# A change to a kernel

A Trainium2 kernel in Tile. Each change is traced through the code before it is run; then its result is given, and at the end why.

## The inputs

From the reference program:

~~~python
D_MODEL = 1024
BATCH = 1
SEQ = 256
DEPTH = 1
D_POOL = D_MODEL // 2
POOL_WINDOWS = (2, 4, 8, 16)
N_POOL_GROUPS = len(POOL_WINDOWS)
POOL_GROUP_DIM = D_POOL // N_POOL_GROUPS
V_HEAD_DIM = 64
N_HEADS = (D_MODEL // 2) // V_HEAD_DIM
D_ATTN = N_HEADS * V_HEAD_DIM
D_MIX = D_POOL + D_ATTN
QK_NOPE_DIM = 64
QK_ROPE_DIM = 32
QK_DIM = QK_NOPE_DIM + QK_ROPE_DIM
Q_LORA_RANK = D_MODEL // 4
KV_LORA_RANK = D_MODEL // 8
ROPE_THETA = 10000.0
Q_BLOCK = 128
D_IN_PROJ = D_POOL + Q_LORA_RANK + KV_LORA_RANK + QK_ROPE_DIM
N_EXPERTS = 32
TOP_K = 4
D_EXPERT = D_MODEL
SWIGLU_ALPHA = 1.702
SWIGLU_LIMIT = 7.0
MOE_BLOCK = 128
RMS_EPS = 1e-6
HEAD_DIM = 64
N_HEADS_2 = D_MODEL // HEAD_DIM
ML_HEADS = N_HEADS_2 // 4
FOX_HEADS = (N_HEADS_2 - ML_HEADS) // 2
MOBA_HEADS = N_HEADS_2 - ML_HEADS - FOX_HEADS
FOX_W = FOX_HEADS * HEAD_DIM
ML_W = ML_HEADS * HEAD_DIM
MOBA_W = MOBA_HEADS * HEAD_DIM
ML_CHUNK = 64
ML_CONV = 4
MOBA_BLOCK = 256
MOBA_TOPK = 3
ALIBI_MAX = 8.0
def setup_inputs(seed=0):
    out = dict(first_inputs(seed))
    for name, value in second_inputs(seed + 1).items():
        if name != "x":
            out[name + "_2"] = value
    return out
def setup_inputs(seed=0):
    import zlib
    import numpy as np
    out = dict(_drawn_inputs(seed))
    spreads = {}
    factors = {'b_gate_up': 8.0,
     'b_down': 8.0,
     'b_ada_2': 5.238,
     'norm1_g_2': 8.0,
     'norm2_g_2': 8.0,
     'fox_f_bias_2': 8.0,
     'fox_q_g_2': 8.0,
     'fox_k_g_2': 8.0,
     'ml_conv_b_2': 64.0,
     'ml_i_bias_2': 64.0,
     'ml_f_bias_2': 8.0,
     'ml_h_g_2': 53.041,
     'moba_q_g_2': 8.0,
     'moba_k_g_2': 8.0}
    for name, (base, spread) in spreads.items():
        noise = np.random.default_rng([zlib.crc32(name.encode()), seed]).standard_normal(out[name].shape)
        drawn = base * np.exp(spread * noise) if base else spread * noise
        out[name] = __import__('jax').numpy.asarray(drawn.astype(out[name].dtype))
    for name, factor in factors.items():
        out[name] = (out[name] * factor).astype(out[name].dtype)
    return out
~~~

## The kernel

This version passes the check below. Parts that the changes do not touch are left out, as marked.

~~~python
import math
from contextlib import contextmanager
import numpy as np
import concourse.bass as bass
import concourse.tile as tile
from concourse import mybir
from concourse._compat import with_exitstack
F32 = mybir.dt.float32
F32R = mybir.dt.float32r
BF = mybir.dt.bfloat16
I32 = mybir.dt.int32
U32 = mybir.dt.uint32
AF = mybir.ActivationFunctionType
OP = mybir.AluOpType
AX = mybir.AxisListType
PSUM = bass.MemoryType.PSUM
P = 128
T = 256
NT = 2
D = 1024
KD = 8
E = 32
CAP = 64
GRP = 4
OVF = 20
NH = 8
FOX, ML, MOBA = 6, 4, 6
FF = 2816
EPS = 1e-6
NEG = -1.0e30
MAGIC = 12582912.0
TWO_PI = 2.0 * math.pi
RING_W = 2048
KEPT = (0, 1, 2, 3, 4, 5, 8)
SPL = (6, 7, 12)
BIG = (10, 11)
YAT = 9
EXTRA = (14, 15, 16, 17, 18, 19)
VECS = (("g_attn_norm", 8), ("g_q_a", 2), ("g_kv_a", 1), ("g_out_pool", 4), ("g_out_attn", 4), ("g_ffn_norm", 8),
        ("norm1_g_2", 8), ("norm2_g_2", 8), ("ml_conv_w_2", 16), ("ml_conv_b_2", 4), ("c_2", 8), ("ml_h_g_2", 2),
        ("b_ada_2", 48), ("fox_q_g_2", 1), ("fox_k_g_2", 1), ("moba_q_g_2", 1), ("moba_k_g_2", 1),
        ("g_final", 8), ("pool_scale", 4), ("b_pool", 4))
ROWS = ("b_router", "fox_f_bias_2", "ml_i_bias_2", "ml_f_bias_2")
COLS = {}
NVEC = 0
for _n, _c in VECS:
    COLS[_n] = NVEC
    NVEC += _c
def pack(inputs):
    arrays = {k: np.ascontiguousarray(v) for k, v in inputs.items()}
    cols = []
    for name, n in VECS:
        v = arrays.pop(name).reshape(-1)
        if v.size == 64:
            v = np.concatenate([v, v])
        cols.append(v.reshape(n, P).T)
    rows = np.concatenate([arrays.pop(name).reshape(1, -1) for name in ROWS], axis=1)
    cols.append(np.repeat(rows, P, axis=0))
    cols.append(np.ascontiguousarray(arrays.pop("positions").reshape(NT, P).T).view(np.float32))
    arrays["vecs"] = np.ascontiguousarray(np.concatenate(cols, axis=1))
    arrays["w_router"] = np.ascontiguousarray(arrays["w_router"].reshape(KD, P, E).transpose(1, 0, 2))
    bias = arrays["b_gate_up"].reshape(E, 2, 2, 512).transpose(2, 0, 1, 3)
    arrays["bias"] = np.ascontiguousarray(np.repeat(bias[:, None], 2, axis=1).reshape(P, 2, 512))
    def block(name, k, nk, o, n):
        w = arrays[name]
        w = w.reshape(-1, P, w.shape[-1])
        return w[k:k + nk, :, o:o + n].transpose(1, 0, 2)
    moe = np.empty((E, 6, P, 2 * RING_W), np.float32)
    wg, wd = arrays["w_gate_up"].reshape(E, 4, 2, P, 2 * D), arrays["w_down"].reshape(E, 2, 4, P, D)
    moe[:, :4] = wg.transpose(0, 1, 3, 2, 4).reshape(E, 4, P, 4 * D)
    moe[:, 4:] = wd.transpose(0, 1, 3, 2, 4).reshape(E, 2, P, 4 * D)
    rest = [block(*src).reshape(-1) for _, src in specs() if len(src) == 5 and src[0] != "moe"]
    for name in {src[0] for _, src in specs() if len(src) == 5 and src[0] != "moe"} | {"w_gate_up", "w_down"}:
        arrays.pop(name, None)
    arrays["moe"] = moe
    arrays["rest"] = np.concatenate(rest)
    return arrays
def specs():
    out = []
    def add(key, *src):
        out.append((key, src))
    for k, n in W_R:
        add(("w_r", k), "w_in", k, n, 512, 416)
    for k in range(0, KD, 4):
        add(("w_u", k), "w_in", k, 4, 0, 512)
    add("w_q_b", "w_q_b", 0, 2, 0, 768)
    add("w_kv_b", "w_kv_b", 0, 1, 0, 1024)
    nada = [0]
    def ada(n):
        for i in range(nada[0], nada[0] + n):
            o, m, k, j = ADA[i]
            add(("ada", i), "w_ada_2", k, j, o, m)
        nada[0] += n
    for g in HEAD:
        if g == "pool":
            add("w_pool", "w_pool", 0, 4, 0, P)
        elif g == "ada":
            ada(1)
        elif g < 2:
            add(("w_op", g), "w_out", 0, 4, g * 512, 512)
        else:
            add(("w_out", g), "w_out", g, 2, 0, 1024)
    def dn(e):
        n = 2 if e == E - 1 else 4
        for k in range(0, KD, n):
            add(("dn", e, k), "moe", e, 4 + k // 4, k % 4, n)
    for e in range(E):
        for k in range(0, KD, 2):
            add(("gu", e, k), "moe", e, k // 2, 0, 2)
            if (e, k) == BD_AT:
                add(("bd",), "b_down")
        if e and e != OVF + 1:
            dn(e - 1)
        if e in (OVF, E - 1):
            dn(e)
    off = {"fq": (0, 384), "fk": (384, 384), "fv": (768, 390), "mqk": (1158, 512), "mv": (1670, 256),
           "mo": (1926, 264), "bq": (2190, 384), "bk": (2574, 384), "bv": (2958, 384)}
    for g in PROJ:
        if isinstance(g, int):
            ada(g)
            continue
        h = int(g[-1])
        add((g[:-1], h), "w_in_2", 4 * h, 4, *off[g[:-1]])
    for k in range(0, KD, 2):
        add(("wo2", k), "w_out_2", k, 2, 0, 1024)
    ada(4)
    for b in range(FF // 256):
        add(("fg", b), "w_gate_up_2", 0, KD, b * 256, 256)
        add(("fu", b), "w_gate_up_2", 0, KD, FF + b * 256, 256)
        add(("fd", b), "w_down_2", 2 * b, 2, 0, 1024)
    return out
RS = -1.0 / 8192
PROJ = ('fv0', 3, 'fv1', 'mo0', 1, 'mo1', 1, 'fq0', 1, 'fq1', 'fk0', 'fk1', 1, 'mqk0', 1, 2, 'mqk1', 'mv0', 1, 'mv1',
        'bq0', 1, 'bq1', 'bk0', 'bk1', 'bv0', 'bv1')
ADA = [(0, 2048, k, 1) for k in range(8)] + [(2048, 2048, k, 1) for k in range(8)] + [
    (4096, 1024, k, 2) for k in range(0, 8, 2)] + [(5120, 1024, k, 2) for k in range(0, 8, 2)]
HEAD = ('ada', 'ada', 'ada', 'pool', 'ada', 'ada', 'ada', 'ada', 'ada', 0, 1, 4, 6)
W_R = ((0, 2), (2, 2), (4, 4))
WARM = (14, 24)
BD_AT = (1, 6)
MODE = "ddddpppp" "pppppppp" "ddpp" "pppp"
GRPS = (0, 8, 16, 20, 24)
STEPS = (3, 2, 0, 0)
ASTEP = 2
QSTEP = (0, 1)
ADAT = (10, 11, 13, 15, 15, 15, 16, 17, 18, 20, 20, 20, 20)
F1 = 2
HT = 3
W1 = (2, 0, 1, 1, 1, 1, 0, 0, 0)
W2 = (1, 1, 1, 1, 1, 1, 2, 2, 1, 1, 2, 1)
W3 = (2, 1, 2, 0, 1, 2, 2, 1, 2)
LAST = ('gu', 31, 4)
SCAT_AT, TURN_AT = 1, 5
class Net:
    def __init__(self, ctx, tc, a, out):
        self.tc, self.nc, self.a, self.out = tc, tc.nc, a, out
        self.const = ctx.enter_context(tc.tile_pool(name="const", bufs=1))
        self.ringp = ctx.enter_context(tc.tile_pool(name="ring", bufs=1))
        self.uid = 0
        self.space = [None] * 7
        self.phase(F32, 0, 1, 2, 3, 4, 6)
        self.phase(F32R, 5)
        self.slots, self.held_by = sorted(KEPT + SPL + (YAT,)), {}
        self.kept = set(KEPT)
        self.turn = {"s": 0, "b": 0, "c": 0}
        self.ps = ctx.enter_context(tc.tile_pool(name="ps", bufs=4, space=PSUM))
        self.loads, self.tiles = [], {}
        self.issued = 0
    @contextmanager
    def ordered(self, *engines):
        bb = self.nc.cur_bb.bb
        n = len(bb.instructions)
        yield
        last = {}
        info = mybir.DependencyInfo(mybir.DependencyClass.NoSync, mybir.DependencyReason.DATA)
        for i in bb.instructions[n:]:
            if i.engine in engines:
                if i.engine in last:
                    self.tc.add_manual_dep(i, last[i.engine], info, reason="ordered")
                last[i.engine] = i.name
    def nm(self, s):
        self.uid += 1
        return f"{s}_{self.uid}"
    def tl(self, pool, shape, tag, bufs=1, dt=F32):
        return pool.tile(shape, dt, name=self.nm(tag), tag=tag, bufs=bufs)
    def acc(self):
        return self.ps.tile([P, 512], F32, name=self.nm("acc"), tag="acc", bufs=4)
    def tr(self):
        return self.ps.tile([P, 512], F32, name=self.nm("tr"), tag="tr", bufs=4)
    def plan(self, key, src, shape):
        self.loads.append((key, src, shape))
    def pick(self, n):
        free = [g for g in self.slots if self.issued < self.last or g in self.kept]
        if n == 1:
            return free[:1]
        for i, g in enumerate(free):
            if g ^ 1 in free[:i]:
                return [g & ~1, g | 1]
        return []
    def granule(self, g, n=1):
        return self.space[g // 2][:, g % 2 * RING_W:(g % 2 + n) * RING_W]
    def pump(self, upto=None):
        while self.issued < (upto or len(self.loads)):
            key, src, shape = self.loads[self.issued]
            n = 1
            for s in shape[1:]:
                n *= s
            got = self.pick(1 if n <= RING_W else 2)
            if not got:
                return
            for g in got:
                self.slots.remove(g)
            self.held_by[key] = got
            v = self.granule(got[0], len(got))[:shape[0], :n]
            if len(shape) == 3:
                v = v.rearrange("p (a b) -> p a b", a=shape[1])
            self.tc.keep_in_program_order(self.nc.sync.dma_start(v, src))
            self.tiles[key] = v
            self.issued += 1
    def phase(self, dt, *which):
        for i in which:
            self.space[i] = self.ringp.tile([P, RING_W * (1 if i == 6 else 2)], dt, name=self.nm("ring"), tag=f"ring{i}", bufs=1)
    def next_of(self, tag, dt=F32R):
        i = self.turn[tag]
        self.turn[tag] = i + 1
        if tag == "c":
            return self.ringp.tile([P, RING_W], dt, name=self.nm("cols"), tag=f"cols{i % 2}", bufs=1)
        return self.granule((SPL if tag == "s" else BIG)[i % (3 if tag == "s" else 2)])
    def big(self, shape, dt, tag="b"):
        n = 1
        for d in shape[1:]:
            n *= d
        t = self.next_of(tag, dt)[:shape[0], :n]
        return t.rearrange("p (a b) -> p a b", a=shape[1])
    def deepen(self, ep):
        self.phase(F32, 5)
        self.space += [ep.tile([P, 2 * RING_W], F32, name=f"extra{i}") for i in range(len(EXTRA) // 2)]
        self.slots += EXTRA + BIG
        self.pump()
    def chunk(self, key):
        return self.tiles[key]
    def release(self, key):
        self.slots += self.held_by.pop(key)
        self.pump()
    def table(self, i):
        nc = self.nc
        return nc.scalar.add_instruction(mybir.InstLoadActFuncSet(name=nc.get_next_instruction_name(),
                                                                  act_func_set_id=i, ins=[], outs=[]))
    def vcol(self, name, i=0, n=1):
        o = COLS[name] + i
        return self.vt[:, o:o + n]
    def mm(self, out, l, r, start, stop):
        self.nc.tensor.matmul(out, lhsT=l, rhs=r, start=start, stop=stop, skip_group_check=True)
    def mm3(self, out, l, r, start, stop):
        self.mm(out, l[0], r[0], start, False)
        self.mm(out, l[1], r[0], False, False)
        self.mm(out, l[0], r[1], False, stop)
    def pair(self, tag="s"):
        return self.next_of(tag)
# ... lines 260 to 273 left out
    def halves(self, w, t, pool=None):
        n = 1
        for d in w.shape[1:]:
            n *= d
        if pool is None:
            hi, lo = t[:, :n], t[:, RING_W // 2:RING_W // 2 + n]
        else:
            hi, lo = (self.tl(pool, [P, 1024], t, 3, F32R)[:, :n] for t in ("wh", "wl"))
        if len(w.shape) == 3:
            hi, lo = (t.rearrange("p (a b) -> p a b", a=w.shape[1]) for t in (hi, lo))
        return hi, lo
# ... lines 285 to 314 left out
    def meansq(self, dst, src, n, scratch):
        self.nc.scalar.activation(scratch, src, AF.Square, bias=0.0, scale=1.0 / math.sqrt(n), accum_out=dst)
    def warm(self, n):
        p = self.tr()
        for i in range(n):
            self.nc.tensor.transpose(p[:, :P], self.ident, self.ident)
    def rows_T(self, src, nk, k0, tt, hi, lo):
        nc = self.nc
        for g in range(0, nk, 4):
            p = self.tr()
            for j in range(4):
                nc.tensor.transpose(p[:, j * P:(j + 1) * P], src[:, (g + j) * P:(g + j + 1) * P], self.ident)
            t = p.rearrange("p (a b) -> p a b", a=4)
            dh, dl = (d[:, k0 + g:k0 + g + 4, tt * P:(tt + 1) * P] for d in (hi, lo))
            nc.scalar.copy(dh, t)
            nc.vector.tensor_tensor(dl, t, dh, op=OP.subtract)
    def plan_loads(self):
        a, at = self.a, 0
# ... lines 333 to 351 left out
    def constants(self):
        nc, a, c = self.nc, self.a, self.const
        self.eps = c.tile([P, 1], F32, name="eps")
        nc.vector.memset(self.eps, EPS)
        self.table(6)
        self.x = c.tile([P, NT, D], F32, name="x")
# ... lines 358 to 361 left out
        self.vt = c.tile([P, NVEC + 46 + NT], F32, name="vt")
# ... lines 363 to 365 left out
        self.ident = c.tile([P, P], F32, name="ident")
# ... lines 367 to 369 left out
    def constants2(self, hp):
        nc, a, c = self.nc, self.a, self.const
        self.dist = ji = c.tile([P, T], F32, name="ji")
# ... lines 373 to 375 left out
        self.tri = c.tile([P, P], F32, name="tri")
        nc.vector.tensor_scalar(self.tri, ji[:, :P], 0.0, None, op0=OP.is_ge)
        self.stri = c.tile([P, P], F32, name="stri")
        nc.vector.tensor_scalar(self.stri, ji[:, :P], 0.0, None, op0=OP.is_gt)
        self.ones = c.tile([P, P], F32, name="ones")
        nc.vector.memset(self.ones, 1.0)
        self.mask = c.tile([P, T], F32, name="mask")
# ... lines 383 to 385 left out
        self.iota_e = c.tile([P, E], F32, name="iota_e")
        nc.gpsimd.iota(self.iota_e, pattern=[[1, E]], base=0, channel_multiplier=0, allow_small_or_imprecise_dtypes=True)
        self.iota_c = c.tile([P, CAP], F32, name="iota_c")
# ... lines 389 to 391 left out
        self.bgu = c.tile([P, 2, 512], F32R, name="bgu")
        self.selb = c.tile([P, 2, E], F32, name="selb")
    def constants3(self):
        nc = self.nc
        nc.gpsimd.tensor_tensor(self.wrt, self.wrt, self.vcol("g_ffn_norm", 0, KD)[:, :, None].to_broadcast([P, KD, E]),
                                op=OP.mult)
        nc.gpsimd.memset(self.selb, 0.0)
        for q in range(4):
            r = slice(32 * q, 32 * q + 32)
            nc.gpsimd.tensor_copy(self.selb[r, q // 2, :], self.ident[r, r])
# ... lines 402 to 499 left out
    def head(self):
        nc, c = self.nc, self.const
        tl = self.tl
        with self.tc.tile_pool(name="hp", bufs=1, reuse_waits="tile") as hp:
# ... lines 504 to 508 left out
            ET = mybir.EngineType
# ... lines 510 to 524 left out
            H = lambda k, tt: (Hh[:, k, tt * P:(tt + 1) * P], Hl[:, k, tt * P:(tt + 1) * P])
# ... lines 526 to 605 left out
            def scores(h, p):
                self.mm(p[:, 0:P], qT[:, h, 0:P], kT[:, h, 0:P], True, True)
                self.mm(p[:, P:384], qT[:, h, P:T], kT[:, h, :], True, True)
            def finish(h, p, r):
                i = h // 2
                ya = tl(hp, [P, NT, P], "ya", 2)
                nc.vector.tensor_tensor(ya.rearrange("p t (h d) -> p t h d", h=2), p, r, op=OP.mult)
                late.append((i, ya))
            def flush():
                while late:
                    i, ya = late.pop()
                    q = self.tr()
                    for tt in range(NT):
                        nc.tensor.transpose(q[:, tt * P:(tt + 1) * P], ya[:, tt, :], self.ident)
                    nc.scalar.copy(Mh[:, 4 + i, :], q[:, :T])
                    nc.vector.tensor_tensor(Ml[:, 4 + i, :], q[:, :T], Mh[:, 4 + i, :], op=OP.subtract)
                    for tt in range(NT):
                        self.meansq(mq[:, tt, i:i + 1], ya[:, tt, :], 512, scr[:, tt * P:(tt + 1) * P])
            def wsplit(k, n):
                if k < 4:
                    return self.split(self.chunk(("w_op", n))[:, k:k + 2, :], hp, self.vcol("g_out_pool", k, 2))
                w = self.chunk(("w_out", k))[:, :, n * 512:(n + 1) * 512]
                return self.split(w, hp, self.vcol("g_out_attn", k - 4, 2))
            def wmm(p, w, k, tt, k0):
                for j in range(2):
                    l = (Mh[:, k + j, tt * P:(tt + 1) * P], Ml[:, k + j, tt * P:(tt + 1) * P])
                    self.mm3(p, l, (w[0][:, j], w[1][:, j]), k + j == k0, k + j == k0 + 3)
            def wadd(p, r, tt, n):
                d = self.x[:, tt, n * 512:(n + 1) * 512]
                nc.vector.scalar_tensor_tensor(d, p, r[:, tt:tt + 1], d, op0=OP.mult, op1=OP.add)
            def inv(ms, tag):
                r = self.rsqrt_act(hp, ms, tag, NT)
                nc.vector.tensor_scalar(r, r, -0.5, None, op0=OP.mult)
                return r
# ... lines 640 to 750 left out
    def ada_setup(self):
        nc, c = self.nc, self.const
        self.cs = c.tile([P, KD], F32, name="cs")
        v = self.vcol("c_2", 0, KD)
        nc.scalar.activation(self.cs, v, AF.Exp, bias=0.0, scale=-1.0)
        nc.vector.tensor_scalar(self.cs, self.cs, 1.0, None, op0=OP.add)
        nc.vector.reciprocal(self.cs, self.cs)
        nc.vector.tensor_tensor(self.cs, self.cs, v, op=OP.mult)
        self.mod = c.tile([P, 48], F32, name="mod")
        self.adan, self.aacc = 0, None
        self.mr = c.tile([P, 512], F32, name="mr")
# ... lines 762 to 801 left out
    def ada_to(self, n):
        self.ada_step(n - self.adan)
    def ada_finish(self, o, m):
        nc = self.nc
        n = m // 512
        p = self.tr()
        for i in range(4):
            nc.tensor.transpose(p[:, i * P:(i + 1) * P], self.mr[:, i * P:(i + 1) * P], self.ident)
        p = p.rearrange("p (i j x) -> p i j x", i=4, j=4)[:, :, :, 0]
        c = o // P
        d = self.mod[:, c:c + 4 * n].rearrange("p (j i) -> p i j", i=4)
        nc.vector.tensor_tensor(d, p[:, :, :n], self.vcol("b_ada_2", c, 4 * n).rearrange("p (j i) -> p i j", i=4), op=OP.add)
        if n < 4:
            nc.vector.tensor_tensor(d, p[:, :, n:], d, op=OP.add)
    def late_constants(self):
        nc, c = self.nc, self.const
        self.ada_finish(0, 2048)
        self.A1 = c.tile([P, KD], F32, name="A1")
        nc.vector.scalar_tensor_tensor(self.A1, self.mod[:, 8:16], 1.0, self.vcol("norm1_g_2", 0, KD), op0=OP.add,
                                       op1=OP.mult)
        self.qg = c.tile([P, 2], F32, name="qg")
        for i, n in enumerate(("fox", "moba")):
            nc.vector.scalar_tensor_tensor(self.qg[:, i:i + 1], self.vcol(n + "_q_g_2"), 0.125 * RS * RS,
                                           self.vcol(n + "_k_g_2"), op0=OP.mult, op1=OP.mult)
    def rowbc(self, dst, colsl, scale=1.0):
        nc = self.nc
        for n in range(2):
            p = self.tr()
            for j in range(4):
                k = n * 4 + j
                self.mm(p[:, j * P:(j + 1) * P], colsl[:, k:k + 1].to_broadcast([P, P]), self.ident, True, True)
            nc.scalar.activation(dst[:, n * 512:(n + 1) * 512], p, AF.Copy, scale=scale)
    def route_tiles(self, hp):
        tl = self.tl
        self.rt = [tl(self.const, [P, NT, n], t) for n, t in ((E, "lg"), (8, "v8"))]
        self.rt += [tl(hp, [P, NT, 8], "i8", 1, U32), tl(hp, [P, NT, 8], "if8")]
        self.hs = tl(hp, [P, NT, 2], "hs")
        self.hT = [tl(hp, [P, 4, T], "hT")]
        for t, n in (("msf", 1), ("raf", 1), ("rbf", 1), ("rao", NT), ("rbo", NT)):
            tl(hp, [P, n], t, 2)
    def route_setup(self, hp):
        c, tl = self.const, self.tl
        self.hh = self.big([P, NT, D], F32R, "c")
        self.hl = self.big([P, NT, D], F32R, "c")
        self.hT.append(tl(hp, [P, 1024], "wh", 3).rearrange("p (a b) -> p a b", a=4))
        self.lp = self.tr()
        self.G, self.rk, self.sel = (c.tile([P, NT, E], F32, name=n) for n in ("G", "rk", "sel"))
        self.rf = c.tile([P, NT], F32, name="rf")
# ... lines 850 to 863 left out
    def route_split(self, tt, n):
        nc = self.nc
        sl = slice(n * 512, (n + 1) * 512)
        x = self.x[:, tt, sl]
        hi = nc.scalar.copy(self.hh[:, tt, sl], x)
        lo = nc.vector.tensor_tensor(self.hl[:, tt, sl], x, self.hh[:, tt, sl], op=OP.subtract)
        if n:
            self.tc.keep_in_program_order(hi)
            self.tc.keep_in_program_order(lo)
# ... lines 873 to 902 left out
        nv = self.tl(mp, [P, NT], "nv")
        gs = self.tl(mp, [P, NT], "gs")
        keep = self.tc.keep_in_program_order
        keep(nc.vector.tensor_scalar(nv, v8[:, :, 0], -1.0, None, op0=OP.mult))
        for tt in range(NT):
            keep(nc.scalar.activation(ex[:, tt, :], lg[:, tt, :], AF.Exp, bias=nv[:, tt:tt + 1], scale=1.0))
        for tt in range(NT):
            keep(nc.vector.scalar_tensor_tensor(ex[:, tt, :], ex[:, tt, :], 1.0, sel[:, tt, :], op0=OP.mult, op1=OP.mult,
                                                accum_out=gs[:, tt:tt + 1]))
        nc.vector.reciprocal(gs, gs)
        for tt in range(NT):
            nc.vector.tensor_scalar(self.G[:, tt, :], ex[:, tt, :], gs[:, tt:tt + 1], None, op0=OP.mult)
    def counts(self, mp):
        nc = self.nc
        p = self.tr()
        for tt in range(NT):
            self.mm(p[:, 0:E], self.ones, self.sel[:, tt, :], tt == 0, tt == 1)
        cm = self.tl(mp, [P, 1], "cm")
        nc.vector.tensor_reduce(out=cm, in_=p[:, 0:E], axis=AX.X, op=OP.max)
        self.cmax = mp.tile([P, 1], I32, name="cmax")
        nc.vector.tensor_copy(self.cmax, cm)
        self.cnt = mp.tile([P, E], I32, name="cnt")
        nc.vector.tensor_copy(self.cnt, p[:, 0:E])
        self.Go = mp.tile([P, NT, E], F32, name="Go")
        nc.vector.scalar_tensor_tensor(self.Go, self.rk, float(CAP) + 0.5, self.G, op0=OP.is_gt, op1=OP.mult)
    def moe(self):
        nc, c, tl = self.nc, self.const, self.tl
        with self.tc.tile_pool(name="mp", bufs=1, reuse_waits="tile") as mp, \
                self.tc.tile_pool(name="ep", bufs=1, side="right", reuse_waits="tile") as ep:
            self.deepen(ep)
            xg, ST, pend = {}, {}, {}
            PM, PD = {}, {}
            acts, turned = {}, {}
            def select(g):
                e0 = g * GRP
                Pm = tl(mp, [P, NT, GRP, CAP], "Pm", 1, F32R)
                for tt in range(NT):
                    nc.vector.tensor_tensor(Pm[:, tt], self.rk[:, tt, e0:e0 + GRP][:, :, None].to_broadcast([P, GRP, CAP]),
                                            self.iota_c[:, None, :].to_broadcast([P, GRP, CAP]), op=OP.is_equal)
                PM[g] = Pm
                PD[g] = tl(mp, [P, NT, GRP, 2, CAP], "gF", 1)
                for tt in range(NT):
                    for s in range(2):
                        nc.gpsimd.tensor_copy(PD[g][:, tt, :, s], Pm[:, tt])
            def scale(g):
                rg = tl(mp, [P, 512], "rg")[:, :GRP * CAP]
                p = self.tr()
                for tt in range(NT):
                    self.mm(p[:, :256], self.rf[:, tt:tt + 1].to_broadcast([P, P]),
                            PM[g][:, tt].rearrange("p a b -> p (a b)").bitcast(F32), tt == 0, tt == 1)
                nc.scalar.copy(rg, p[:, :256])
                return rg
            def part(g, p, k, i):
                src = (self.hh, self.hl)[i]
                for j in range(2):
                    for tt in range(NT):
                        self.mm(p[:, j * 256:(j + 1) * 256], src[:, tt, (k + j) * P:(k + j + 1) * P],
                                PM[g][:, tt].rearrange("p a b -> p (a b)"), i + j + tt == 0, i == 1 and tt == 1)
            def evac(g, p, k, rg):
                x = tl(mp, [P, 2, GRP * CAP], "xg", 4)
                for j in range(2):
                    nc.vector.scalar_tensor_tensor(x[:, j, :], p[:, j * 256:(j + 1) * 256], self.vcol("g_ffn_norm", k + j), rg,
                                                   op0=OP.mult, op1=OP.mult)
                xg[g, k] = x
            def gather(g, rg, k):
                p = self.tr()
                part(g, p, k, 0)
                part(g, p, k, 1)
                evac(g, p, k, rg)
            def gather_first():
                select(0)
                self.route_split(1, 1)
                ps = [self.tr(), self.tr(), self.acc(), self.acc()]
                for k in range(0, KD, 2):
                    part(0, ps[k // 2], k, 0)
                rg = scale(0)
                for k in range(0, KD, 2):
                    part(0, ps[k // 2], k, 1)
                    evac(0, ps[k // 2], k, rg)
                self.gate_values(mp)
            def scat_T(g):
                s_ = tl(mp, [P, GRP, T], "ST", 1, F32R)
                Pd = PD.pop(g)
                for e in range(0, GRP, 2):
                    p = self.tr()
                    for j in range(2):
                        for tt in range(NT):
                            nc.tensor.transpose(p[:, j * T + tt * P:j * T + (tt + 1) * P],
                                                Pd[:, tt, e + j].rearrange("p a b -> p (a b)"), self.ident)
                    nc.vector.tensor_copy(s_[:, e:e + 2, :], p.rearrange("p (a b) -> p a b", a=2))
                ST[g] = s_
            def gate_up(e, rg, hooks):
                g, i = divmod(e, GRP)
                pg, pu = self.acc(), self.acc()
                sb = tl(mp, [P, 2, CAP], "sb", 2, F32R)
                nc.gpsimd.tensor_copy(sb, self.selb[:, :, e:e + 1].to_broadcast([P, 2, CAP]))
                for h, d in enumerate((pg, pu)):
                    self.mm(d, sb.rearrange("p a b -> p (a b)"), self.bgu[:, h, :], True, False)
                for k in range(KD):
                    w = self.chunk(("gu", e, k - k % 2))[:, k % 2]
                    for d, o in ((pg, 0), (pu, 1024)):
                        for s in range(2):
                            nc.tensor.matmul(d[64 * s:64 * s + 64, :], lhsT=xg[g, k - k % 2][:, k % 2, i * CAP:(i + 1) * CAP],
                                             rhs=w[:, o + s * 512:o + (s + 1) * 512], start=False, stop=k == KD - 1,
                                             skip_group_check=True)
                    if k % 2:
                        self.release(("gu", e, k - 1))
                    if rg is not None and k % 2:
                        gather(g + 1, rg, k - 1)
                    if k in hooks:
                        hooks[k]()
                acts[e] = self.swiglu(mp, pg, pu)
            def turn(e):
                act = acts.pop(e)
                p = self.tr()
                for j in range(4):
                    nc.tensor.transpose(p[:, j * P:(j + 1) * P], act[:, j * P:(j + 1) * P], self.ident)
                aT = turned[e] = tl(mp, [P, 4, P], "aT", 1)
                nc.scalar.activation(aT.rearrange("p a b -> p (a b)"), p, AF.Copy, scale=0.5)
                if e == E - 1:
                    self.tc.keep_in_program_order(self.table(6))
            def down(e):
                aT = turned.pop(e)
                pd = self.tr()
                n = 2 if e == E - 1 else 4
                for k in range(KD):
                    w = self.chunk(("dn", e, k - k % n))
                    for s in range(2):
                        nc.tensor.matmul(pd[64 * s:64 * s + 64, :], lhsT=aT[:, k % 4, (k // 4) * 64:(k // 4) * 64 + 64],
                                         rhs=w[:, k % n, s * 512:(s + 1) * 512], start=k == 0, stop=k == KD - 1,
                                         skip_group_check=True)
                    if k % n == n - 1:
                        self.release(("dn", e, k + 1 - n))
                yh, yl = tl(mp, [P, 512], "ys", 1, F32R), tl(mp, [P, 512], "yl", 1, F32R)
                i = nc.scalar.copy(yh, pd)
                j = nc.vector.tensor_tensor(yl, pd, yh, op=OP.subtract)
                if e == E - 1:
                    keep = self.tc.keep_in_program_order
                    keep(i)
                    keep(j)
                    self.phase(F32R, 3, 5, 6)
                    w = self.chunk(("fv", 0))
                    self.pre = [(w[:, 2 * q:2 * q + 2, :], *self.halves(w[:, 2 * q:2 * q + 2, :], self.pair("bs"[q])))
                                for q in range(2)]
                    for w, hi, lo in self.pre:
                        keep(nc.scalar.copy(hi, w))
                pend[e] = yh, yl
            def scatter(e):
                g, i = divmod(e, GRP)
                ys = pend.pop(e)
                for tt in range(NT):
                    for s in range(2):
                        p = self.tr()
                        for j in range(2):
                            ins = nc.tensor.matmul(p, lhsT=ST[g][64 * s:64 * s + 64, i, tt * P:(tt + 1) * P],
                                                   rhs=ys[j][64 * s:64 * s + 64, :], start=j == 0, stop=j == 1)
                            self.tc.keep_in_program_order(ins)
                        d = self.x[:, tt, s * 512:(s + 1) * 512]
                        ins = nc.vector.scalar_tensor_tensor(d, p, self.G[:, tt, e:e + 1], d, op0=OP.mult, op1=OP.add)
                        if e == E - 1:
                            self.tc.keep_in_program_order(ins)
            def b_down():
                GT = tl(mp, [E, T], "Pm")
                p = self.tr()
                for tt in range(NT):
                    nc.tensor.transpose(p[:E, tt * P:(tt + 1) * P], self.G[:, tt, :], self.ident)
                nc.vector.tensor_copy(GT, p[:E, :T])
                for tt in range(NT):
                    for n in range(2):
                        p = self.tr()
                        i = nc.tensor.matmul(p, lhsT=GT[:, tt * P:(tt + 1) * P], rhs=self.chunk(("bd",))[:, n * 512:(n + 1) * 512], start=True,
                                             stop=True)
                        self.tc.keep_in_program_order(i)
                        d = self.x[:, tt, n * 512:(n + 1) * 512]
                        nc.vector.tensor_tensor(d, p, d, op=OP.add)
                self.release(("bd",))
            gather_first()
            rg = None
            for e in range(E):
                hooks = {}
                if e - 2 in pend:
                    hooks[SCAT_AT] = lambda e=e: scatter(e - 2)
                if e - 1 in acts:
                    hooks[TURN_AT] = lambda e=e: turn(e - 1)
                gate_up(e, rg, hooks)
                rg = None
                if e - 1 in turned:
                    down(e - 1)
                if e == 0:
                    self.counts(mp)
                    self.late_constants()
                if e % GRP == 1 and e // GRP not in ST:
                    scat_T(e // GRP)
                if e == 1:
                    b_down()
                if e % GRP == GRP - 2 and e // GRP + 1 < E // GRP:
                    select(e // GRP + 1)
                    rg = scale(e // GRP + 1)
                if e in (OVF, E - 1):
                    turn(e)
                    scatter(e - 1)
                    if e // GRP not in ST:
                        scat_T(e // GRP)
                    down(e)
                if e == OVF:
                    scatter(e)
                    self.overflow(mp)
                if e == E - 3:
                    self.gF = tl(mp, [P, D], "gF")
                    self.rowbc(self.gF, self.vcol("g_final", 0, KD))
            self.y = self.granule(YAT).rearrange("p (a b) -> p a b", a=NT)
            self.s = self.const.tile([P, NT, 4], F32, name="sz")
            scr = tl(mp, [P, D], "gc", 1, BF)
            def sums(tt, h):
                x, y, s = self.x, self.y, self.s[:, tt]
                sl = slice(h * 512, (h + 1) * 512)
                (nc.vector if tt else nc.gpsimd).tensor_tensor(y[:, tt, sl], x[:, tt, sl], self.gF[:, sl], op=OP.mult)
                if tt and h:
                    nc.vector.tensor_tensor_reduce(out=scr[:, sl], in0=x[:, tt, sl], in1=x[:, tt, sl], scale=1.0 / D,
                                                   scalar=0.0, op0=OP.mult, op1=OP.add, accum_out=s[:, h:h + 1])
                else:
                    self.meansq(s[:, h:h + 1], x[:, tt, sl], D, scr[:, sl])
                self.meansq(s[:, 2 + h:3 + h], y[:, tt, sl], D, scr[:, sl])
            scatter(E - 1)
            for tt in range(NT):
                for h in range(2):
                    sums(tt, h)
    def swiglu(self, mp, pg, pu):
        nc = self.nc
        gc = mp.tile([P, 512], F32, name=self.nm("gc"), tag="gc", bufs=1)
        sg = mp.tile([P, 512], F32, name=self.nm("sg"), tag="sg", bufs=1)
        uc = mp.tile([P, 512], F32, name=self.nm("uc"), tag="uc", bufs=1)
        nc.vector.tensor_scalar(gc, pg, 7.0, None, op0=OP.min)
        nc.scalar.activation(sg, gc, AF.Tanh, scale=0.851)
        nc.vector.tensor_scalar(uc, pu, 7.0, -7.0, op0=OP.min, op1=OP.max)
        nc.vector.scalar_tensor_tensor(uc, uc, 1.0, gc, op0=OP.add, op1=OP.mult)
        nc.vector.scalar_tensor_tensor(sg, sg, 1.0, uc, op0=OP.add, op1=OP.mult)
        return sg
    def overflow(self, mp):
        nc, tc, a = self.nc, self.tc, self.a
        wm = a["moe"]
        bg = a["b_gate_up"].rearrange("l e n -> (l e) n")
        def piece(src):
            w = mp.tile([P, 512], F32, name=self.nm("ow"), tag="Pm", bufs=1)
            nc.sync.dma_start(w, src)
            return w
        def expert(e, tt, hT):
            pd = [self.acc(), self.acc()]
            for n in range(2):
                ps = [self.acc(), self.acc()]
                for k in range(KD):
                    for i in range(2):
                        c = i * 1024 + n * 512
                        o = k % 2 * 2048 + c
                        w = piece(wm[bass.ds(e, 1), k // 2, :, o:o + 512].rearrange("o p n -> p (o n)"))
                        self.mm(ps[i], hT[:, k, :], w, k == 0, k == KD - 1)
                gu = []
                for i in range(2):
                    c = i * 1024 + n * 512
                    b = mp.tile([P, 512], F32, name=self.nm("ob"), tag=("rg", "ys")[i], bufs=1)
                    nc.sync.dma_start(b, bg[bass.ds(e, 1), c:c + 512].to_broadcast([P, 512]))
                    nc.vector.tensor_tensor(b, ps[i], b, op=OP.add)
                    gu.append(b)
                act = self.swiglu(mp, gu[0], gu[1])
                p = self.tr()
                for j in range(4):
                    nc.tensor.transpose(p[:, j * P:(j + 1) * P], act[:, j * P:(j + 1) * P], self.ident)
                aT = mp.tile([P, 4, P], F32, name=self.nm("oT"), tag="aT", bufs=1)
                nc.scalar.activation(aT.rearrange("p a b -> p (a b)"), p, AF.Copy, scale=0.5)
                for k in range(4):
                    for i in range(2):
                        c = k * 1024 + i * 512
                        w = piece(wm[bass.ds(e, 1), 4 + n, :, c:c + 512].rearrange("o p n -> p (o n)"))
                        self.mm(pd[i], aT[:, k, :], w, n + k == 0, n == 1 and k == 3)
            for i in range(2):
                d = self.x[:, tt, i * 512:(i + 1) * 512]
                nc.vector.scalar_tensor_tensor(d, pd[i], self.Go[:, tt, bass.ds(e, 1)], d, op0=OP.mult, op1=OP.add)
        m = nc.values_load(self.cmax[0:1, 0:1], min_val=0, max_val=T)
        with tc.If(m > CAP):
            for tt in range(NT):
                hT = self.tl(mp, [P, KD, P], "gF", 1)
                for g in range(0, KD, 4):
                    h = self.tl(mp, [P, 512], "ys", 1)
                    sl = slice(g * P, g * P + 512)
                    nc.vector.tensor_tensor(h, self.hh[:, tt, sl], self.hl[:, tt, sl], op=OP.add)
                    nc.vector.tensor_scalar(h, h, self.rf[:, tt:tt + 1], None, op0=OP.mult)
                    p = self.tr()
                    for j in range(4):
                        nc.tensor.transpose(p[:, j * P:(j + 1) * P], h[:, j * P:(j + 1) * P], self.ident)
                    nc.vector.tensor_tensor(hT[:, g:g + 4, :], p.rearrange("p (a b) -> p a b", a=4),
                                            self.vcol("g_ffn_norm", g, 4)[:, :, None].to_broadcast([P, 4, P]), op=OP.mult)
                with tc.For_i(0, E, 1) as e:
                    n = nc.values_load(self.cnt[0:1, bass.ds(e, 1)], min_val=0, max_val=T)
                    with tc.If(n > CAP):
                        expert(e, tt, hT)
    def rsqrt_neg2(self, pool, v, n, tag):
        nc = self.nc
        r = self.tl(pool, [P, n], "ra" + tag)
        t = self.tl(pool, [P, n], "rb" + tag)
        nc.scalar.activation(r, v, AF.Ln, bias=0.0, scale=1.0)
        nc.scalar.activation(r, r, AF.Exp, bias=0.0, scale=-0.5)
        nc.vector.tensor_tensor(t, r, r, op=OP.mult)
        nc.vector.tensor_tensor(t, t, v, op=OP.mult)
        nc.vector.scalar_tensor_tensor(t, t, 3.0, r, op0=OP.subtract, op1=OP.mult)
        return t
    def row_scale(self, bp, r):
        nc = self.nc
        p = self.tr()
        for tt in range(NT):
            i = nc.tensor.matmul(p[:, tt * P:(tt + 1) * P], lhsT=r[:, tt:tt + 1].to_broadcast([P, P]), rhs=self.ident,
                                 start=True, stop=True)
            self.tc.keep_in_program_order(i)
        t = self.tl(bp, [P, T], "rw")
        nc.scalar.activation(t, p[:, :T], AF.Copy, scale=-0.5)
        return t
    def columns(self, x):
        ps = []
        for k in range(0, KD, 2):
            p = self.acc().rearrange("p (a b) -> p a b", a=2)
            for j in range(2):
                for tt in range(NT):
                    self.nc.tensor.transpose(p[:, j, tt * P:(tt + 1) * P], x[:, tt, (k + j) * P:(k + j + 1) * P], self.ident)
            ps.append(p)
        return ps
    def modulate(self, bp, ps, Xh, Xl, A, sh, r, then=None):
        nc = self.nc
        for k in range(0, KD, 2):
            t = self.tl(bp, [P, 2, T], "ht", 2)
            for j in range(2):
                c = k + j
                nc.vector.scalar_tensor_tensor(t[:, j], ps[k // 2][:, j], A[:, c:c + 1], r, op0=OP.mult, op1=OP.mult)
                nc.scalar.activation(Xh[:, c, :], t[:, j], AF.Identity, bias=sh[:, c:c + 1], scale=1.0)
                nc.vector.scalar_tensor_tensor(Xl[:, c, :], t[:, j], sh[:, c:c + 1], Xh[:, c, :], op0=OP.add, op1=OP.subtract)
            if then and k == 0:
                then()
    def block2(self):
        nc, x, tl = self.nc, self.x, self.tl
        with self.tc.tile_pool(name="bp", bufs=1, reuse_waits="tile") as bp:
            s, y = self.s, self.y
            v = tl(bp, [P, NT, 2], "vz")
            self.adat = iter(ADAT + (20,) * 20)
            self.g1 = []
            ps = self.columns(y)
            self.ada_to(next(self.adat))
            nc.vector.tensor_tensor(v, s[:, :, 0:4:2], s[:, :, 1:4:2], op=OP.add)
            nc.vector.tensor_scalar(v[:, :, 0], v[:, :, 0], EPS, None, op0=OP.add)
            nc.vector.scalar_tensor_tensor(v[:, :, 1], v[:, :, 0], EPS, v[:, :, 1], op0=OP.mult, op1=OP.add)
            r = self.rsqrt_neg2(bp, v.rearrange("p a b -> p (a b)"), 2 * NT, "z").rearrange("p (a b) -> p a b", a=NT)
            low = lambda w, hi, lo: self.tc.keep_in_program_order(nc.vector.tensor_tensor(lo, w, hi, op=OP.subtract))
            low(*self.pre[0])
            rw = self.row_scale(bp, r[:, :, 1])
            self.ada_to(next(self.adat))
            r1 = tl(bp, [P, NT], "r1")
            nc.vector.tensor_scalar(r1, r[:, :, 0], -0.5, None, op0=OP.mult)
            Xh = self.big([P, KD, T], F32R, "c")
            Xl = self.big([P, KD, T], F32R, "c")
            self.modulate(bp, ps, Xh, Xl, self.A1, self.mod[:, 0:8], rw, lambda: low(*self.pre[1]))
            self.pre = [t[1:] for t in self.pre]
            def rescale():
                for tt in range(NT):
                    i = nc.scalar.activation(x[:, tt, :], y[:, tt, :], AF.Copy, scale=r1[:, tt:tt + 1])
                    self.tc.keep_in_program_order(i)
            g2 = self.tl(bp, [P, D], "g2")
            self.mixer(bp, Xh, Xl, g2, rescale)
            Xh = self.big([P, KD, T], F32R, "c")
            Xl = self.big([P, KD, T], F32R, "c")
            A2 = self.tl(bp, [P, KD], "A2")
            nc.vector.scalar_tensor_tensor(A2, self.mod[:, 32:40], 1.0, self.vcol("norm2_g_2", 0, KD), op0=OP.add,
                                           op1=OP.mult)
            scr = tl(bp, [P, D], "scr", 1, BF)
            s = tl(bp, [P, NT, 2], "vy")
            v = tl(bp, [P, NT], "vx")
            for tt in range(NT):
                for h in range(2):
                    self.meansq(s[:, tt, h:h + 1], x[:, tt, h * 512:(h + 1) * 512], D, scr[:, :512])
            ps = self.columns(x)
            self.ada_to(22)
            nc.vector.scalar_tensor_tensor(v, s[:, :, 0], EPS, s[:, :, 1], op0=OP.add, op1=OP.add)
            rw = self.row_scale(bp, self.rsqrt_neg2(bp, v, NT, "y"))
            self.ada_to(24)
            self.modulate(bp, ps, Xh, Xl, A2, self.mod[:, 24:32], rw)
            self.ffn(bp, Xh, Xl, g2)
    def mixer(self, bp, Xh, Xl, g2, rescale):
        nc, x = self.nc, self.x
        def tl(shape, tag, bufs=1, dt=F32):
            return self.tl(bp, shape, tag, bufs, dt)
        def proj(name, n, p):
            for h in range(2):
                w = self.chunk((name, h))
                for q in range(2):
                    s = self.pre.pop(0) if self.pre else self.split(w[:, 2 * q:2 * q + 2, :])
                    for kk in range(2):
                        k = 4 * h + 2 * q + kk
                        for tt in range(NT):
                            l = (Xh[:, k, tt * P:(tt + 1) * P], Xl[:, k, tt * P:(tt + 1) * P])
                            self.mm3(p[tt][:, :n], l, (s[0][:, kk, :], s[1][:, kk, :]), k == 0, k == KD - 1)
                    if q:
                        self.release((name, h))
                    yield
        def xs(name, n):
            p = [self.acc(), self.acc()]
            for _ in proj(name, n, p):
                pass
            return p
        def take(gen, n):
            for _ in range(n):
                next(gen, None)
        def heads(p, out, gain):
# ... lines 1311 to 1320 left out
            def transposed():
                for tt in range(NT):
                    q = self.tr()
                    for j in range(3):
                        nc.tensor.transpose(q[:, j * P:(j + 1) * P], sq[:, tt, j * P:(j + 1) * P], self.ident)
                    qv = q[:, :384].rearrange("p (a b) -> p a b", a=3)
                    if gain is None:
                        nc.scalar.copy(out[:, :, tt * P:(tt + 1) * P], qv)
                    else:
                        nc.scalar.activation(out[:, :, tt * P:(tt + 1) * P], qv, AF.Copy, scale=gain)
# ... lines 1331 to 1333 left out
        def to_Y(k, y, gain=None):
            p = self.tr()
            for tt in range(NT):
                nc.tensor.transpose(p[:, tt * P:(tt + 1) * P], y[:, tt, :], self.ident)
            if gain is not None:
                t = tl([P, T], "yt", 2)
                nc.vector.tensor_scalar(t, p[:, :T], gain, None, op0=OP.mult)
            else:
                t = p[:, :T]
            nc.scalar.copy(Yh[:, k, :], t)
            nc.vector.tensor_tensor(Yl[:, k, :], t, Yh[:, k, :], op=OP.subtract)
# ... lines 1345 to 1352 left out
        def p_fv():
            p = xs("fv", 390)
            for tt in range(NT):
                nc.scalar.copy(fv[:, tt, :], p[tt][:, :384])
                nc.vector.tensor_tensor(z[:, tt, 0:6], p[tt][:, 384:390], self.rv[:, 32:38], op=OP.add)
        def p_mo():
            p = xs("mo", 264)
            for tt in range(NT):
                nc.scalar.activation(mo[:, tt, :], p[tt][:, 8:264], AF.Tanh, scale=0.5)
                nc.vector.tensor_tensor(it[:, tt, :], p[tt][:, 0:4], self.rv[:, 38:42], op=OP.add)
                nc.vector.tensor_tensor(z[:, tt, 6:10], p[tt][:, 4:8], self.rv[:, 42:46], op=OP.add)
# ... lines 1364 to 1399 left out
        def qkmm(p, qT, kT, pr, b, last):
            q, k = qT[b:b + 64, pr], kT[b:b + 64, pr]
            self.mm(p[:, 0:P], q[:, 0:P], k[:, 0:P], True, last)
            self.mm(p[:, P:384], q[:, P:T], k, False, last)
        def add_row(p, i, start):
            self.mm(p[:, 0:384], sel[:, i:i + 1].to_broadcast([20, P]), rT, start, True)
        def fin(k0):
            def f(h, p):
                k = k0 + h // 2
                nc.scalar.copy(Yh[:, k, :], p)
                nc.vector.tensor_tensor(Yl[:, k, :], p, Yh[:, k, :], op=OP.subtract)
            return f
# ... lines 1412 to 1415 left out
        def fox(point):
            def scores(h, p):
                qkmm(p, qT0, kT0, h // 2, (h % 2) * 64, False)
                add_row(p, h, False)
            self.attention(bp, FOX, scores, lambda h: self.mask, lambda h, kt: fv[:, kt, h * 64:(h + 1) * 64], 1.0, fin(0),
                           self.tr, point, True)
# ... lines 1422 to 1512 left out
        def moba(point):
            self.attention(bp, MOBA, lambda h, p: qkmm(p, qT1, kT1, h // 2, (h % 2) * 64, True), lambda h: al[0][:, h, :],
                           lambda h, kt: bv[:, kt, h * 64:(h + 1) * 64], 1.0, fin(5), self.tr, point, True)
        def fill1():
            yield from conv()
            p = [self.acc(), self.acc()]
            yield from proj("mv", 256, p)
            for tt in range(NT):
                nc.scalar.copy(mv[:, tt, :], p[tt][:, :256])
        def fill2():
            t = None
            for name, dst, gain in (("bq", qT1, self.qg[:, 1:2]), ("bk", kT1, None), ("bv", None, None)):
                p = [self.acc(), self.acc()]
                for i, _ in enumerate(proj(name, 384, p)):
                    if i == HT and t:
                        t()
                    yield
                if dst is not None:
                    t = heads(p, dst, gain)
            for tt in range(NT):
                nc.scalar.copy(bv[:, tt, :], p[tt][:, :384])
        al = []
        def slopes(n):
            if not al:
                al.append(tl([P, MOBA, T], "al"))
            for h in range(n, n + 2):
                i = nc.vector.scalar_tensor_tensor(al[0][:, h, :], self.dist, 2.0 ** (-8.0 * (h + 1) / MOBA), self.mask,
                                                   op0=OP.mult, op1=OP.add)
                self.tc.keep_in_program_order(i)
# ... lines 1542 to 1544 left out
            def prepare(k):
                ws[k] = self.split(self.chunk(("wo2", k - k % 2))[:, k % 2, :])
            def early(q):
                w = self.chunk(("fg", 0))
                self.pre.append(self.split(w[:, 4 * q:4 * q + 4, :], pin=True))
            def part(k, tt, n, last):
                l = (Yh[:, k, tt * P:(tt + 1) * P], Yl[:, k, tt * P:(tt + 1) * P])
                self.mm3(po[tt][n], l, [t[:, n * 512:(n + 1) * 512] for t in ws[k]], k == 0, last)
            def add(tt, n):
                d = self.x[:, tt, n * 512:(n + 1) * 512]
                t = tl([P, 512], "sq", 2)
                keep = self.tc.keep_in_program_order
                keep(nc.vector.tensor_tensor(t, po[tt][n], self.g1[0][:, n * 512:(n + 1) * 512], op=OP.mult))
                keep(nc.vector.tensor_tensor(d, t, d, op=OP.add))
# ... lines 1559 to 1583 left out
        def ada():
            self.ada_to(next(self.adat))
            if self.adan >= 16 and not self.g1:
                self.g1.append(tl([P, D], "q4", 3))
                self.ada_finish(2048, 2048)
                self.rowbc(self.g1[0], self.mod[:, 16:24])
        def flush():
            for f in late:
                f()
            late.clear()
# ... lines 1594 to 1608 left out
        def b1(h, c):
            if c == 0:
                flush()
            take(f1, W1[h // 2 * 3 + c])
            if c == 2:
                ada()
        def b2(h, c):
            if c == 0:
                flush()
                if h < 3:
                    slopes(2 * h)
            take(f2, W2[h * 3 + c])
            if c == 2:
                ada()
        def b3(h, c):
            if h and c == 0:
                flush()
            take(f3, W3[h // 2 * 3 + c])
            if h == 0 and c == 2:
                flush()
# ... lines 1629 to 1670 left out
        def down(b):
            w = self.chunk(("fd", b))
            ah, al = act.pop(b)
            ws = []
            for j in range(2):
                ws.append(self.split(w[:, j, :]))
            for tt in range(NT):
                for n in range(2):
                    for j in range(2):
                        self.mm3(po[tt][n], (ah[:, j, tt * P:(tt + 1) * P], al[:, j, tt * P:(tt + 1) * P]),
                                 [t[:, n * 512:(n + 1) * 512] for t in ws[j]], b == 0 and j == 0, b == nb - 1 and j == 1)
            self.release(("fd", b))
# ... lines 1683 to 1699 left out
def build(ctx, tc, a, out):
    n = Net(ctx, tc, a, out)
    n.plan_loads()
    n.last = [l[0] for l in n.loads].index(LAST)
    n.constants()
    n.pump()
    n.ada_setup()
    n.head()
    n.moe()
    n.block2()
_OUTS = [((1, 256, 1024), "float32")]
def kernel(**inputs):
# ... lines 1712 to 1718 left out
    for name, a in pack(inputs).items():
        arrays[f"in_{name}_dram"] = a
        args[name] = nc.dram_tensor(f"in_{name}_dram", a.shape, _mybir.dt.from_np(a.dtype), kind="ExternalInput").ap()
    shape, dtype = _OUTS[0]
    out = nc.dram_tensor("out_0_dram", shape, _mybir.dt.from_np(_np.dtype(dtype)), kind="ExternalOutput").ap()
# ... lines 1724 to 1728 left out
~~~

## The check

Each version is built for the chip and then run in the instruction-level simulator with its race detector on. The run must end, and the outputs must be finite and agree with the reference within bounds. A version can fail by a data race, a semaphore race, a deadlock, NaN or inf, wrong values, a read of memory that it has not written, or a refusal by the build. The simulator fills memory that was never written with NaN and refuses most reads of bytes that still belong to an earlier tile. Tile gives a tile its slot at its first write; tiles of one tag take their slots in the order in which the code first writes them, while other ready work may be reordered; a deadlock over slots is found when the kernel is built.

## Change 1, to the kernel above

~~~diff
--- before.py
+++ after.py
@@ -22,7 +22,7 @@
 E = 32
 CAP = 64
 GRP = 4
-OVF = 20
+OVF = 30
 NH = 8
 FOX, ML, MOBA = 6, 4, 6
 FF = 2816
@@ -1100,14 +1100,15 @@
                     rg = scale(e // GRP + 1)
                 if e in (OVF, E - 1):
                     turn(e)
-                    scatter(e - 1)
+                    if e - 1 in pend:
+                        scatter(e - 1)
                     if e // GRP not in ST:
                         scat_T(e // GRP)
                     down(e)
                 if e == OVF:
                     scatter(e)
                     self.overflow(mp)
-                if e == E - 3:
+                if e == OVF:
                     self.gF = tl(mp, [P, D], "gF")
                     self.rowbc(self.gF, self.vcol("g_final", 0, KD))
             self.y = self.granule(YAT).rearrange("p (a b) -> p a b", a=NT)
~~~

### Trace

1. Hunk by hunk.
 - `OVF = 20` becomes 30. It is read in `specs()` (position of the `dn` loads) and in the `moe()` loop (early turn/down/scatter and `overflow`).
 - `scatter(e - 1)` becomes conditional on `e - 1 in pend`. This touches `pend` and the tags `ys`/`yl`.
 - `self.gF` and its `rowbc` move from e = 29 to e == OVF = 30, after `overflow`. This touches tag `gF` and PSUM tag `tr`.

2. Load order in `specs()`. At e=29 it adds gu29 x4, dn28 x2. At e=30 it adds gu30 x4, then dn(29) (30 != 31), then dn(30), since 30 is in `(OVF, E - 1)`. At e=31 it adds gu31 x4; `e != OVF + 1` is false, so dn(30) is not repeated; dn(31) follows with n=2, four pieces. Every dn is planned exactly once: dn20 now comes at e=21, dn30 at e=30. `pack` filters out "moe" sources, so `rest` keeps its order. How `plan_loads` consumes these specs is left out.

3. Loop trips by hand.
 - e=20: no longer special. The hooks run scatter(18) and turn(19), then down(19).
 - e=21: scatter(19), turn(20), down(20); `scat_T(5)` runs here. ST[4] is last needed by scatter(19), a hook inside `gate_up(21)`, so it is read before `scat_T(5)` rewrites tag `ST`.
 - e=30: hooks scatter(28), turn(29); down(29) sets pend[29]. Then turn(30). 29 is in `pend`, so scatter(29) runs. ST[7] exists from e=29. down(30), scatter(30), overflow.
 - e=31: 29 is not in `pend` and 30 is not in `acts`, so there are no hooks; 30 is not in `turned`. turn(31); 30 is not in `pend`, so the new guard skips. Without it, `pend.pop(30)` would raise. down(31), and scatter(31) after the loop.
 Each expert is turned, taken down and scattered once. `ys` with one buffer is always scattered before the next `down`.

4. Is consumption still in load order? Consumed: gu30, dn29, dn30, gu31, dn31. Loaded: the same. FIFO holds.

5. Can the ring starve at LAST = ('gu',31,4)? There are 19 granules: nine pairs plus granule 12. The nine loads ahead of gu31,4 are gu30,2/4/6, dn29 x2, dn30 x2, gu31,0/2. From there on, `pick` takes only KEPT: pairs (0,1), (2,3), (4,5) and single 8. Three of the nine pairs are kept, so even in the worst placing they come free at dn30,4, gu31,0 and gu31,2. gu31,4 is then issued by the first and gu31,6 by the second, both before being read. The four dn31 pieces and fv0 are single granules; with gu31 consumed, seven kept granules serve five loads. No missing key in `self.tiles`.

6. Are the unkept granules quiet before `self.phase(F32R, 3, 5, 6)` and `granule(YAT)`? The last load allowed there is gu31,2, consumed in `gate_up(31)`. dn30, now possibly in unkept granules, is read by `down(30)` at e=30. Both precede `down(31)`.

7. Does `overflow` at e=30 take a slot still holding live data? It uses `gF`, `ys`, `Pm`, `rg`, `aT`, gc/sg/uc.
 - `gF`: PD[7] was written by select(7) at e=26 and popped by scat_T(7) at e=29.
 - `Pm`: PM[7] was last read in gather(7) inside gate_up(27).
 - `rg`: last read there too.
 - `aT` and `ys`: expert 30 is done after scatter(30).
 Live across it are `xg[7,k]` and ST[7], whose tags overflow does not use. `hh`/`hl` sit in `cols`, next claimed in block2, and `cnt`, `cmax`, `Go`, `rf` are own tiles.

8. Would `gF` be overwritten by `hT`? Left at e=29 it would share the one buffer with `hT` at e=30. The moved line follows `overflow`, so the final `gF` is written after; no later `select` exists (`7 + 1 < 8` is false). `sums` reads it after scatter(31). `rowbc` writes both 512-wide halves outside the `If`.

9. Could loads straddling the `If` deadlock? Loads pumped in `down(30)` wait on matmuls written before the `If`; those needing gu31's release are written later. `x` gets sums only, so the later position of overflow adds rounding-order changes alone. Table 6 is loaded at turn(31), after the last Tanh of `moe()`.

10. Weighing: the riskiest access is `gF` sharing its slot with `hT`; `if e == OVF:` placed after `self.overflow(mp)` closes it. The guard closes the missing key at e=31. No fault was found on the printed lines; the forecast is a pass.

Verdict before the run: it passes the check (chance of passing: 88 in 100).

### Result

The version passed the check.

## Why change 1 passed

A near version deadlocked:

~~~text
DeadlockException: Deadlock detected!
Tile gF_813_4888 (needed by I-4887, BassTileConditionalBlock from kernel.py::1182) is waiting for a slot of tag 'gF' of pool 'mp' (bufs=1); all of that tag's slots are held by gF_782_4704.
If the tiles on a line above must be live at the same time, raise bufs= for their tag or give some of them another tag.
  line 1725, in kernel: with _tile.TileContext(nc) as tc:
~~~

From that version to this one:

~~~diff
--- before.py
+++ after.py
@@ -1109,5 +1109,5 @@
                     scatter(e)
                     self.overflow(mp)
-                if e == E - 3:
+                if e == OVF:
                     self.gF = tl(mp, [P, D], "gF")
                     self.rowbc(self.gF, self.vcol("g_final", 0, KD))
~~~

The version holds because the final `gF` is claimed after the last other user of its slot. The tag `gF` of pool `mp` has one buffer. It is shared by `PD[g]`, by `hT` inside `overflow` and by `self.gF`, and `self.gF` stays live until `sums` reads it after `scatter(E - 1)`.

With `OVF = 30`, `overflow` runs at e = 30. `PD[7]` was popped by `scat_T(7)` at e = 29. `if e == OVF:` stands below `self.overflow(mp)`, so `hT` comes first and is finished, then `gF`. No `select` follows, since `e // GRP + 1 < E // GRP` reads 8 < 8.

The near version kept `if e == E - 3:`, so `gF` was written at e = 29, before `overflow`. Its message fits: `gF_813`, needed by a BassTileConditionalBlock, waits while `gF_782` holds the only slot. The holder is `self.gF`, likely; the message gives only tile names. Its release needs the `sums` reads, which the code writes after the conditional block.

The rule comes from the message: a new tile of a tag needs a free slot, so with one buffer a holder that must be live at the same time blocks it for ever. In the starting kernel `OVF = 20` put `hT` ahead of the e = 29 claim.

On a chip. No chip run of this version is shown, and a pass in the simulator leaves that open.

The trace in hindsight. The forecast was right. Step 8 decided it: it set the moved line after `overflow`, noted that no later `select` exists, and found the reader in `sums`. It put the danger as an overwrite; the near run shows that the e = 29 placement ends as a slot deadlock at build.

The recounts agree: 19 granules in nine pairs plus granule 12, nine loads ahead of gu31,4, and dn30 planned once.

The result settles the ring doubt of step 5 and the conditional-block doubt of step 9 for the build. Step 2 left the consuming code in `plan_loads` open, as it is left out. Whether the test inputs enter the `If` is not shown by any run.

To carry over. When a change moves a block that claims a tile of a one-buffer tag, list every other claimant of that tag in written order and check that each earlier holder's last reader is written before the next claim.
